# A change to a kernel

A Trainium2 kernel in raw Bass. Each change is traced through the code before it is run; then its result is given, and at the end why.

## The inputs

From the reference program:

~~~python
D_MODEL = 1024
BATCH = 1
SEQ = 1024
DEPTH = 1
HEAD_DIM = 64
N_Q_HEADS = 8
N_KV_HEADS = 2
GROUP = N_Q_HEADS // N_KV_HEADS
ATTN_WIDTH = N_Q_HEADS * HEAD_DIM
KV_WIDTH = N_KV_HEADS * HEAD_DIM
WINDOW = 128
BLOCK = 128
ROPE_THETA = 10000.0
LRU_WIDTH = D_MODEL // 2
LRU_HEADS = 8
LRU_BLOCK = LRU_WIDTH // LRU_HEADS
LRU_C = 8.0
CONV_WIDTH = 4
N_EXPERTS = 32
TOP_K = 4
D_EXPERT = D_MODEL
SWIGLU_LIMIT = 7.0
SWIGLU_ALPHA = 1.702
MOE_CHUNK = 128
NORM_EPS = 1e-6
NEG_INF = -1e30
IN_SPLITS = (ATTN_WIDTH, KV_WIDTH, KV_WIDTH, LRU_WIDTH, LRU_WIDTH, D_MODEL, D_MODEL)
IN_WIDTH = sum(IN_SPLITS)
kernel_name = "hybrid_swa_sink_rglru_moe_block"
_drawn_inputs = setup_inputs
def setup_inputs(seed: int = 0) -> dict:
    key = jax.random.key(seed)
    ks = jax.random.split(key, 24)
    f32 = jnp.float32
    nrm = lambda k, shape, scale: jax.random.normal(k, shape, f32) * scale
    a0 = jax.random.uniform(ks[9], (DEPTH, LRU_WIDTH), f32, 0.9, 0.999)
    s0 = a0 ** (1.0 / LRU_C)
    lru_lambda = jnp.log(s0) - jnp.log1p(-s0)
    return {
        "x": nrm(ks[0], (BATCH, SEQ, D_MODEL), 1.0),
        "positions": jnp.broadcast_to(jnp.arange(SEQ, dtype=jnp.int32), (BATCH, SEQ)),
        "norm_mix_g": 1.0 + nrm(ks[1], (DEPTH, D_MODEL), 0.02),
        "w_in": nrm(ks[2], (DEPTH, D_MODEL, IN_WIDTH), D_MODEL ** -0.5),
        "conv_w": nrm(ks[3], (DEPTH, CONV_WIDTH, LRU_WIDTH), CONV_WIDTH ** -0.5),
        "conv_b": nrm(ks[4], (DEPTH, LRU_WIDTH), 0.01),
        "w_rg": nrm(ks[5], (DEPTH, LRU_HEADS, LRU_BLOCK, LRU_BLOCK), LRU_BLOCK ** -0.5),
        "b_rg": nrm(ks[6], (DEPTH, LRU_WIDTH), 0.01),
        "w_ig": nrm(ks[7], (DEPTH, LRU_HEADS, LRU_BLOCK, LRU_BLOCK), LRU_BLOCK ** -0.5),
        "b_ig": nrm(ks[8], (DEPTH, LRU_WIDTH), 0.01),
        "lru_lambda": lru_lambda,
        "attn_sinks": nrm(ks[10], (DEPTH, N_Q_HEADS), 0.5),
        "w_attn_o": nrm(ks[11], (DEPTH, ATTN_WIDTH, D_MODEL), ATTN_WIDTH ** -0.5),
        "w_lru_o": nrm(ks[12], (DEPTH, LRU_WIDTH, D_MODEL), LRU_WIDTH ** -0.5),
        "w_out": nrm(ks[13], (DEPTH, D_MODEL, D_MODEL), D_MODEL ** -0.5),
        "norm_ffn_g": 1.0 + nrm(ks[14], (DEPTH, D_MODEL), 0.02),
        "w_router": nrm(ks[15], (DEPTH, D_MODEL, N_EXPERTS), D_MODEL ** -0.5),
        "b_router": nrm(ks[16], (DEPTH, N_EXPERTS), 0.01),
        "w_gate_up": nrm(ks[17], (DEPTH, N_EXPERTS, D_MODEL, 2 * D_EXPERT), D_MODEL ** -0.5),
        "b_gate_up": nrm(ks[18], (DEPTH, N_EXPERTS, 2 * D_EXPERT), 0.01),
        "w_down": nrm(ks[19], (DEPTH, N_EXPERTS, D_EXPERT, D_MODEL), D_EXPERT ** -0.5),
        "b_down": nrm(ks[20], (DEPTH, N_EXPERTS, D_MODEL), 0.01),
        "norm_final_g": 1.0 + nrm(ks[21], (D_MODEL,), 0.02),
    }
def setup_inputs(seed=0):
    import zlib
    import numpy as np
    out = dict(_drawn_inputs(seed))
    spreads = {}
    factors = {'b_rg': 22.093,
     'b_ig': 7.015,
     'attn_sinks': 8.0,
     'b_gate_up': 8.0,
     'b_down': 8.0,
     'norm_final_g': 7.556}
    for name, (base, spread) in spreads.items():
        noise = np.random.default_rng([zlib.crc32(name.encode()), seed]).standard_normal(out[name].shape)
        drawn = base * np.exp(spread * noise) if base else spread * noise
        out[name] = __import__('jax').numpy.asarray(drawn.astype(out[name].dtype))
    for name, factor in factors.items():
        out[name] = (out[name] * factor).astype(out[name].dtype)
    return out
~~~

## The kernel

This version passes the check below. Parts that the changes do not touch are left out, as marked.

~~~python
import concourse.bass as bass
from concourse import mybir
from contextlib import ExitStack
import math
SEQ, D = 1024, 1024
P = 128
NT = SEQ // P
KD = D // P
HALF = 512
N_Q, N_KV, HD = 8, 2, 64
GROUP = N_Q // N_KV
QW, KVW, LW = N_Q * HD, N_KV * HD, D // 2
LM = LW // P
CONV = 4
NE, TOPK = 32, 4
# ... lines 16 to 22 left out
UNIT = KD * HALF
SHIFT = 4
SUBS = 24
NBUF = 4
TAIL_ROWS_AT, TAIL_GU_AT, TAIL_ACT_AT, NEXT_ROWS_AT = 13, 16, 21, 20
# ... lines 28 to 33 stand in the diff
LIMIT, ALPHA = 7.0, 1.702
SIG_LIMIT = 1.0 / (1.0 + math.exp(-LIMIT * ALPHA))
# ... lines 36 to 39 left out
def hybrid_decoder_block(nc, x, positions, norm_mix_g, w_in, conv_w, conv_b, w_rg, b_rg, w_ig, b_ig,
# ... lines 41 to 61 left out
    with ctx:
        def sb(name, shape, dt=f32):
            return ctx.enter_context(nc.sbuf_tensor(name, shape, dt))
        def sem(name):
            return ctx.enter_context(nc.semaphore(name))
# ... lines 67 to 74 left out
        ring = sb("ring", [P, SLOTS * UNIT])
        at_m = next_base()
        region_m = sb("region_m", [P, LM * (SEQ + 3) + LM * SEQ])
# ... lines 78 to 81 left out
        def over(name, shape, base, col):
            return nc.alloc_sbuf_tensor_at(name, shape, f32r, offset=base + 4 * col)
# ... lines 84 to 87 left out
        def half_slot(n, count=1):
            return ring[:, n * UNIT // 2:(n + count) * UNIT // 2]
        def unit_view(ap, k):
            return ap.rearrange("p (k n) -> p k n", k=k)
        def f32r_view(name, slot_, shape):
            return nc.alloc_sbuf_tensor_at(name, [P] + shape, f32r, offset=at_ring + 4 * int(slot_ * UNIT))
        hT_hi, hT_lo = f32r_view("hT_hi", 4, [KD, SEQ]), f32r_view("hT_lo", 6, [KD, SEQ])
        lruT = unit_view(half_slot(0, 2), LM)
        wxr_sb, wyr_sb = unit_view(half_slot(0, 2), KD), unit_view(half_slot(2, 2), KD)
        wxr_lo, wyr_lo = f32r_view("wxr_lo", 0, [KD, LW]), f32r_view("wyr_lo", 1, [KD, LW])
# ... lines 98 to 104 stand in the diff
        g_lo = [f32r_view(f"g_lo{b}", 1 + 0.5 * b, [KD, 2 * P]) for b in range(2)]
        wo_sb = [unit_view(half_slot(8, 2), KD), unit_view(half_slot(10, 2), KD)]
        mask_first = sb("mask_first", [P, 2 * P])[:]
        xin = unit_view(region_m[:, 0:NT * D], NT)
        xr = unit_view(region_m[:, 0:LM * (SEQ + 3)], LM)
        xc = unit_view(region_m[:, LM * (SEQ + 3):LM * (SEQ + 3) + LM * SEQ], LM)
# ... lines 111 to 117 left out
        igate = unit_view(region_s[:, :], LM)
# ... lines 119 to 136 left out
        bd = pT.rearrange("p (g m n) -> p g m n", g=2, m=LM)
        cos, sin = (take(NT * 32).rearrange("p (t d) -> p t d", t=NT) for _ in range(2))
        squares, ang, turn = region_a[:, 0:D], unit_view(region_a[:, D:D + NT * 32], NT), unit_view(region_a[:, D + NT * 32:D + 2 * NT * 32], NT)
        a2 = prob[0].rearrange("p h k -> p (h k)")
        at[0] = 0
        sgate = [[take(HALF) for _ in range(2)] for _ in range(2)]
        def pieces(name, count, width):
# ... lines 144 to 152 stand in the diff
        m_hi = [over(f"m_hi{q}", [P, KD, P], at_s, 1536 + q * D) for q in range(2)]
        m_lo = over("m_lo", [P, KD, SEQ], at_m, 0)
        at[0] = 0
        xb = [take(D), take(D)]
# ... lines 157 to 187 left out
        wrt = sb("wrt", [P, KD, NE])
# ... lines 189 to 193 left out
        brt = sb("brt", [P, NE])
        gmix = sb("gmix", [P, KD])
        pos_i, pos_f = sb("pos_i", [P, NT], i32), sb("pos_f", [P, NT])
        freq = sb("freq", [P, HD // 2])
        convw, convb = sb("convw", [P, CONV, LM]), sb("convb", [P, LM])
        brg, big, lam = sb("brg", [P, LM]), sb("big", [P, LM]), sb("lam", [P, LM])
        clam = sb("clam", [P, 6, LM])
        sink = sb("sink", [P, N_Q])
# ... lines 202 to 210 left out
        psum = ctx.enter_context(nc.psum_tensor("psum", [P, 8 * HALF], f32))
        def bank(n, count=1):
            return psum[:, n * HALF:(n + count) * HALF]
        rows_tile_in = [sem(f"rows_tile_in{t}") for t in range(NT)]
        gmix_in, consts_in, small_built = sem("gmix_in"), sem("consts_in"), sem("small_built")
        ident_built, eps_built = sem("ident_built"), sem("eps_built")
        ssq_done, rms_done, rinv_done, xn_done, xT_done, hT_hi_done, hT_lo_done = (
            sem(n) for n in ("ssq_done", "rms_done", "rinv_done", "xn_done", "xT_done", "hT_hi_done", "hT_lo_done"))
        in_hi_done, in_lo_done = sem("in_hi_done"), sem("in_lo_done")
        wxr_in, wyr_in, wq_in, wkv_in, wao_in, wlo_in = (
# ... lines 221 to 237 stand in the diff
        wo_mm, x2_done, h2_done, h2T_mm, h2T_done, logit_mm, logit_done = (
            sem(n) for n in ("wo_mm", "x2_done", "h2_done", "h2T_mm", "h2T_done", "logit_mm", "logit_done"))
        xb_in, acc_out, h2_out = ([sem(f"{n}{q}") for q in range(2)] for n in ("xb_in", "acc_out", "h2_out"))
        gffn_in = sem("gffn_in")
        gexp_in, gexp_done, mask_done, rank_mm, slot_done, entry_built, scattered, count_mm, table_done = (
            sem(n) for n in ("gexp_in", "gexp_done", "mask_done", "rank_mm", "slot_done", "entry_built", "scattered",
# ... lines 244 to 265 left out
        N_CONST = 13
        N_BUILT = 7
        @block.sync
        def _(sp):
            def tiles(lo, hi):
                for t in range(lo, hi):
                    sp.dma_start(xin[:, t, :], x_t[t]).then_inc(rows_tile_in[t], 16)
            tiles(0, NT // 2)
# ... lines 274 to 293 stand in the diff
            sp.wait_ge(gate_mm, KD * KD - KD // 2)
            sp.dma_start(wo_sb[0], w_out_v[:, :, 0:HALF]).then_inc(wo_in[0], 16)
            sp.wait_ge(gate_mm, KD * KD)
            sp.dma_start(wo_sb[1], w_out_v[:, :, HALF:D]).then_inc(wo_in[1], 16)
            sp.wait_ge(o_mm, 16 * KD)
            def unit(i, e):
                col = (0, D, HALF, D + HALF, 0, HALF)[i]
                src = wgu_v if i < 4 else wdn_v
# ... lines 302 to 340 left out
        def _(pe):
            mm = nc.tensor.matmul
            tr = nc.tensor.transpose
            pe.wait_ge(ident_built, 1)
            def turn_x(t):
                pe.wait_ge(xn_done, t + 1)
                if t >= 2:
                    pe.wait_ge(hT_lo_done, t - 1)
# ... lines 349 to 351 left out
            def three(dst, w_hi_, w_lo_, m_hi_, m_lo_, first, final):
                mm(dst, w_hi_, m_hi_, start=first, stop=False)
# ... lines 354 to 369 stand in the diff
            for t in range(NT // 2):
                turn_x(t)
# ... lines 372 to 389 stand in the diff
                    pe.wait_ge(v_done, b)
                if b >= 3:
                    pe.wait_ge(oT_done, 2 * (b - 2))
                toks = slice(b * P, (b + 1) * P)
# ... lines 394 to 414 left out
            def scores(b, g):
# ... lines 416 to 418 left out
                for h in range(GROUP):
                    dst, q_ = bank(2 + 2 * g, 2)[:, h * 2 * P:(h + 1) * 2 * P], qT[64 * g:64 * g + 64, h, :]
# ... lines 421 to 465 left out
            for j in range(KD):
                if j >= 1:
                    pe.wait_ge(sgate_done, 4 * j)
                for k in range(KD):
                    n = j * KD + k
                    first, final = k == 0, k == KD - 1
                    hi, lo = g_hi[n % 2], g_lo[j % 2][:, k, :]
                    pe.wait_ge(gate_lo, n + 1)
                    for q in range(2):
                        cols = slice(q * P, (q + 1) * P)
# ... lines 476 to 484 left out
                else:
                    pe.wait_ge(merged_done, 2 * j)
                for k in range(GROUP):
                    for q in range(2):
                        r = (j * GROUP + k) * 2 + q
                        lo = (wao_lo, wlo_lo)[q][:, k, j * P:(j + 1) * P]
# ... lines 491 to 497 stand in the diff
            def router_T(t):
# ... lines 499 to 564 left out
            with pe.Fori(0, MAXS // 2) as pair:
                for u in range(2):
                    j = pair * 2 + u
                    with pe.If(j < total):
# ... lines 569 to 639 left out
                            tail_product(bank(3)[:, QC:2 * QC], (4, 5), acts_of).then_inc(tdown_mm, 1)
# ... lines 641 to 658 stand in the diff
            def square(t):
# ... lines 660 to 662 left out
                act.activation(rms[:, 0, t:t + 1], ssq[:, 0, t:t + 1], ACT.Sqrt, bias=eps[:], scale=1.0 / D).then_inc(rms_done, 1)
            def hT_high(t):
                act.wait_ge(xT_done, t + 1)
                act.activation(hT_hi[:, :, t * P:(t + 1) * P], bank(2 * (t % 2), 2).rearrange("p (k n) -> p k n", k=KD),
                               ACT.Copy).then_inc(hT_hi_done, 1)
            def in_high(dst, src, arrived):
                act.wait_ge(arrived, 16)
# ... lines 670 to 681 stand in the diff
                    hT_high(t - 1)
            hT_high(NT // 2 - 1)
            act.wait_ge(gmix_in, 16)
            in_high(wxr_hi, wxr_sb, wxr_in)
# ... lines 686 to 694 stand in the diff
            for n in range(4, 8):
# ... lines 696 to 723 stand in the diff
                    act.wait_ge(qkT_mm, b + 1)
                    if b >= 1:
# ... lines 726 to 733 stand in the diff
                        act.wait_ge(lru_done, LM)
                    for g in range(N_KV):
# ... lines 736 to 738 left out
                        act.activation(pT, bank(6, 2), ACT.Copy).then_inc(pT_done, 1)
# ... lines 740 to 756 left out
            def gate_high(n):
                j, k = n // KD, n % KD
                if k == 0:
                    act.wait_ge(gates_in[j % 2], 32 * (j // 2 + 1))
# ... lines 761 to 783 stand in the diff
                if j >= 1:
                    act.wait_ge(merged_done, 2 * j)
                for th in range(2):
                    for q in range(2):
                        act.activation(sgate[th][q], bank(2 * th + q), ACT.Sigmoid).then_inc(sgate_done, 1)
# ... lines 789 to 798 left out
            def wo_high(q):
                half = q // 4
                if q % 4 == 0:
                    act.wait_ge(wo_in[half], 16)
                    act.wait_ge(gate_mm, (KD * KD - KD // 2, KD * KD)[half])
                cols = slice((q % 4) * D, (q % 4 + 1) * D)
# ... lines 805 to 822 stand in the diff
                act.wait_ge(x2_done, t + 1)
# ... lines 824 to 914 left out
        def _(pool):
            g = nc.gpsimd
            steps = [0]
            def then(ins):
                steps[0] += 1
                ins.then_inc(pool_step, 1)
                pool.wait_ge(pool_step, steps[0])
# ... lines 922 to 960 left out
            tab_rows = slot_tab[0:NE * SEQ].rearrange("(n p r) w -> n p r w", p=P, r=FILL)
# ... lines 962 to 968 stand in the diff
                g.dma_start(bstage[32 * q:32 * q + 32, 0:2 * D], b_gate_up[0]).then_inc(bias_in, 16)
                g.dma_start(bstage[32 * q:32 * q + 32, 2 * D:3 * D], b_down[0]).then_inc(bias_in, 16)
            pool.wait_ge(merged_done, 2 * KD)
            g.dma_start(gffn, norm_ffn_g[0][None, :].to_broadcast([P, D])).then_inc(gffn_in, 16)
# ... lines 973 to 1064 left out
        def _(dve):
            v = nc.vector
            steps = [0]
            def then(ins):
                steps[0] += 1
                ins.then_inc(dve_step, 1)
                dve.wait_ge(dve_step, steps[0])
# ... lines 1072 to 1104 left out
            def conv(m):
                dve.wait_ge(branch_out, 5 + m)
                then(v.tensor_scalar(xc[:, m, :], xr[:, m, 3:3 + SEQ], convw[:, 3, m:m + 1], convb[:, m:m + 1], ALU.mult, ALU.add))
                for c in (2, 1, 0):
                    ins = v.scalar_tensor_tensor(out=xc[:, m, :], in0=xr[:, m, c:c + SEQ], scalar=convw[:, c, m:m + 1],
                                                 in1=xc[:, m, :], op0=ALU.mult, op1=ALU.add)
                    if c:
# ... lines 1112 to 1117 stand in the diff
            for dst, quarter in ((sin, 0.0), (cos, 0.25)):
                then(v.tensor_scalar(turn, ang, 1.0 / (2 * 3.141592653589793), quarter, ALU.mult, ALU.add))
                then(v.tensor_scalar(turn, turn, MAGIC, None, ALU.add))
                then(v.tensor_scalar(turn, turn, MAGIC, None, ALU.subtract))
                src = ang
                for c in TWO_PI_PARTS:
                    then(v.scalar_tensor_tensor(out=dst, in0=turn, scalar=-c, in1=src, op0=ALU.mult, op1=ALU.add))
                    src = dst
                pi = 3.1415925
                then(v.tensor_scalar(dst, dst, quarter * 2 * 3.141592653589793, pi, ALU.add, ALU.min))
                ins = v.tensor_scalar(dst, dst, -pi, None, ALU.max)
                if quarter:
# ... lines 1130 to 1166 stand in the diff
                if s < NT:
                    dve.wait_ge(qkv_mm, s + 1)
# ... lines 1169 to 1172 left out
                    src = psum[:, 0:nh * HD].rearrange("p (h d) -> p h d", d=HD)
# ... lines 1174 to 1177 left out
                    then(v.tensor_tensor(out=qk[:, :, 0:32], in0=ropa, in1=ropb, op=ALU.subtract))
                    v.tensor_tensor(out=ropa, in0=t2, in1=c_, op=ALU.mult)
                    then(v.tensor_tensor(out=ropb, in0=t1, in1=s_, op=ALU.mult))
# ... lines 1181 to 1192 stand in the diff
                        hs = slice(GROUP * g, GROUP * (g + 1))
# ... lines 1194 to 1211 left out
            def gate_low(n):
                j, k = n // KD, n % KD
# ... lines 1214 to 1227 stand in the diff
                if j == 0:
# ... lines 1229 to 1241 left out
            gate_low(1)
# ... lines 1243 to 1253 stand in the diff
                    mg = merged[:, j, th * HALF:(th + 1) * HALF]
                    v.tensor_tensor(out=mg, in0=sgate[th][0], in1=bank(4 + 2 * th), op=ALU.mult)
                    dve.wait_ge(o_mm, 16 * j + 14 + th + 1)
                    then(v.tensor_tensor(out=sgate[th][1], in0=sgate[th][1], in1=bank(5 + 2 * th), op=ALU.mult))
                    v.tensor_tensor(out=mg, in0=mg, in1=sgate[th][1], op=ALU.add).then_inc(merged_done, 1)
# ... lines 1259 to 1272 left out
            def place_rows(t):
# ... lines 1274 to 1279 left out
                v.scalar_tensor_tensor(out=at_slot[:, t, :], in0=iota_e[:], scalar=float(SEQ), in1=bank(7)[:, 0:NE],
                                       op0=ALU.mult, op1=ALU.add).then_inc(rank_read, 1)
                dve.wait_ge(rank_read, t + 1)
# ... lines 1283 to 1301 stand in the diff
            for t in range(NT):
                dve.wait_ge(wo_mm, t + 1)
                dve.wait_ge(xb_in[t % 2], 16 * (t // 2 + 1))
                v.tensor_tensor(out=xb[t % 2], in0=bank(2 * (t % 2), 2), in1=xb[t % 2], op=ALU.add).then_inc(x2_done, 1)
                dve.wait_ge(rms_done, NT + t + 1)
                v.reciprocal(rinv[:, 1, t:t + 1], rms[:, 1, t:t + 1]).then_inc(rinv_done, 1)
# ... lines 1308 to 1460 left out
    half = HD // 2
    freq = (_np.float32(1.0) / (_np.float32(10000.0) ** (_np.arange(0, HD, 2, dtype=_np.float32) / _np.float32(HD)))).astype(_np.float32)
# ... lines 1463 to 1469 left out
~~~

## The check

Each version is built for the chip and then run in the instruction-level simulator with its race detector on. The run must end, and the outputs must be finite and agree with the reference within bounds. A version can fail by a data race, a semaphore race, a deadlock, NaN or inf, wrong values, a read of memory that it has not written, or a refusal by the build. The simulator fills memory that was never written with NaN and refuses most reads of bytes that still belong to an earlier tile.

## Change 1, to the kernel above

~~~diff
--- before.py
+++ after.py
@@ -28,6 +28,11 @@
 ACT_T = (12, 18)
 FILL = 16
 OBUF = 3
+BRANCH = [("x", m, th) for th in range(2) for m in range(LM)]
+for q, m in enumerate((0, 2)):
+    BRANCH += [("y", q, 0)] + [(g, m_, th) for m_ in (m, m + 1) for g in ("r", "i") for th in range(2)]
+BRANCH += [("y", m, 0) for m in (2, 3)] + [("y", m, 1) for m in range(LM)]
+IN_ORDER = ("x", "y", "kv", "q")
 FAR = 4096
 NEG_INF = -1e30
 LRU_C = 8.0
@@ -98,7 +103,8 @@
         wxr_hi, wyr_hi = f32r_view("wxr_hi", 2, [KD, LW]), f32r_view("wyr_hi", 3, [KD, LW])
         wkv_sb, wkv_lo = unit_view(half_slot(4), KD), f32r_view("wkv_lo", 2, [KD, 2 * KVW])
         wkv_hi = f32r_view("wkv_hi", 2.5, [KD, 2 * KVW])
-        wq_sb, wq_lo, wq_hi = unit_view(half_slot(2, 2), KD), f32r_view("wq_lo", 1, [KD, QW]), f32r_view("wq_hi", 3, [KD, QW])
+        wq_sb = unit_view(region_m[:, 0:UNIT], KD)
+        wq_lo, wq_hi = (nc.alloc_sbuf_tensor_at(n, [P, KD, QW], f32r, offset=at_m + 4 * UNIT * q) for q, n in enumerate(("wq_lo", "wq_hi")))
         wao_sb, wlo_sb = unit_view(half_slot(4, 2), GROUP), unit_view(half_slot(6, 2), LM)
         wao_lo, wlo_lo = f32r_view("wao_lo", 2, [GROUP, D]), f32r_view("wlo_lo", 3, [LM, D])
         g_sb = [unit_view(half_slot(2 + b), KD) for b in range(2)]
@@ -144,9 +150,9 @@
             col = at[0]
             take(count * width)
             return [over(f"{name}{n}", [P, width], at_a, col + n * width)[:] for n in range(count)]
-        g_hi = pieces("g_hi", 2, 2 * P)
+        g_hi = [over(f"g_hi{n}", [P, 2 * P], at_m, 7 * SEQ + n * 2 * P)[:] for n in range(2)]
         o_hi, o_lo = pieces("o_hi", OBUF, HALF), pieces("o_lo", OBUF, HALF)
-        ow_hi = pieces("ow_hi", 2, P)
+        ow_hi = pieces("ow_hi", 2 * GROUP, P)
         bstage = half_slot(4, 2)[:, 0:3 * D]
         wo_lo = [over(f"wo_lo{q}", [P, UNIT], at_ring, (4 + q) * UNIT) for q in range(2)]
         wo_hi = [over(f"wo_hi{q}", [P, UNIT], at_ring, (6 + q) * UNIT) for q in range(2)]
@@ -221,17 +227,18 @@
             sem(n) for n in ("wxr_in", "wyr_in", "wq_in", "wkv_in", "wao_in", "wlo_in"))
         gates_in = [sem(f"gates_in{j}") for j in range(2)]
         wo_in = [sem(f"wo_in{j}") for j in range(2)]
-        bd_zero, bd_in, sin_in, sin_done, clam_exp = (sem(n) for n in ("bd_zero", "bd_in", "sin_in", "sin_done", "clam_exp"))
+        bd_zero, bd_in, sin_in, sin_done, clam_exp, clam_done = (sem(n) for n in ("bd_zero", "bd_in", "sin_in", "sin_done", "clam_exp", "clam_done"))
         branch_mm, branch_out = sem("branch_mm"), sem("branch_out")
-        conv_done, ix_done, expa_done, om_done, sqrt_done, lru_done = (
-            sem(n) for n in ("conv_done", "ix_done", "expa_done", "om_done", "sqrt_done", "lru_done"))
+        conv_done, ix_done, expa_done, om_done, sqrt_done, scan_done, gelu_done, lru_done = (
+            sem(n) for n in ("conv_done", "ix_done", "expa_done", "om_done", "sqrt_done", "scan_done", "gelu_done", "lru_done"))
         qkv_mm, rope_done, v_done, qkT_mm, qkT_done = (
             sem(n) for n in ("qkv_mm", "rope_done", "v_done", "qkT_mm", "qkT_done"))
         score_mm, score_read, negm_done, exp_done, prob_done = (
             sem(n) for n in ("score_mm", "score_read", "negm_done", "exp_done", "prob_done"))
         pT_mm, pT_done, pv_mm, oT_done = (sem(n) for n in ("pT_mm", "pT_done", "pv_mm", "oT_done"))
         gate_mm, sgate_done, merged_done = (sem(n) for n in ("gate_mm", "sgate_done", "merged_done"))
-        gate_hi, gate_lo, o_hi_done, o_lo_done, o_mm = (sem(n) for n in ("gate_hi", "gate_lo", "o_hi_done", "o_lo_done", "o_mm"))
+        gate_hi, gate_lo, o_hi_done, o_lo_done, ow_hi_done, o_mm = (
+            sem(n) for n in ("gate_hi", "gate_lo", "o_hi_done", "o_lo_done", "ow_hi_done", "o_mm"))
         wo_hi_done, wo_lo_done, m_hi_done, m_lo_done = (sem(n) for n in ("wo_hi_done", "wo_lo_done", "m_hi_done", "m_lo_done"))
         columns_done, columns_mm = sem("columns_done"), sem("columns_mm")
         bias_in, bias_done, filled = sem("bias_in"), sem("bias_done"), sem("filled")
@@ -274,20 +281,36 @@
             sp.dma_start(wxr_sb, w_in_v[:, :, OFF_XR:OFF_XR + LW]).then_inc(wxr_in, 16)
             tiles(NT // 2, NT)
             sp.dma_start(wyr_sb, w_in_v[:, :, OFF_YR:OFF_YR + LW]).then_inc(wyr_in, 16)
+            loads = [
+                (pos_i[:], positions[0].rearrange("(t p) -> p t", p=P)),
+                (freq[:], inv_freq[None, :].to_broadcast([P, HD // 2])),
+                (convb[:], conv_b[0].rearrange("(m p) -> p m", p=P)),
+                (brg[:], b_rg[0].rearrange("(m p) -> p m", p=P)),
+                (big[:], b_ig[0].rearrange("(m p) -> p m", p=P)),
+                (lam[:], lru_lambda[0].rearrange("(m p) -> p m", p=P)),
+                (sink[:], attn_sinks[0][None, :].to_broadcast([P, N_Q])),
+                (wrt[:], w_router[0].rearrange("(k p) e -> p k e", p=P)),
+                (brt[:], b_router[0][None, :].to_broadcast([P, NE])),
+            ] + [(convw[:, c, :], conv_w[0, c].rearrange("(m p) -> p m", p=P)) for c in range(CONV)]
+            assert len(loads) == N_CONST
+            with nc.allow_non_contiguous_dma("small vectors, one element per partition"):
+                for dst, src in loads:
+                    sp.dma_start(dst, src).then_inc(consts_in, 16)
             sp.wait_ge(branch_mm, 8)
             sp.dma_start(wkv_sb, w_in_v[:, :, OFF_KV:OFF_KV + 2 * KVW]).then_inc(wkv_in, 16)
-            sp.wait_ge(branch_mm, 16)
+            sp.wait_ge(scan_done, LM)
             sp.dma_start(wq_sb, w_in_v[:, :, OFF_Q:OFF_Q + QW]).then_inc(wq_in, 16)
             def gates(j):
                 for q, off in enumerate((OFF_GA, OFF_GL)):
                     sp.dma_start(g_sb[j % 2][:, :, q * P:(q + 1) * P], w_in_v[:, :, off + P * j:off + P * (j + 1)]).then_inc(gates_in[j % 2], 16)
-            sp.wait_ge(qkv_mm, NT)
+            sp.wait_ge(branch_mm, 32)
             for j in range(2):
                 gates(j)
+            sp.dma_start(wlo_sb, w_lru_o[0].rearrange("(k p) n -> p k n", p=P)).then_inc(wlo_in, 16)
+            sp.wait_ge(qkv_mm, NT)
             wao_v = w_attn_o[0].rearrange("(g h d) n -> g d h n", g=N_KV, h=GROUP)
             for g in range(N_KV):
                 sp.dma_start(wao_sb[64 * g:64 * g + 64], wao_v[g]).then_inc(wao_in, 16)
-            sp.dma_start(wlo_sb, w_lru_o[0].rearrange("(k p) n -> p k n", p=P)).then_inc(wlo_in, 16)
             for j in range(2, KD):
                 sp.wait_ge(gate_mm, KD * (j - 1))
                 gates(j)
@@ -354,16 +377,21 @@
                 mm(dst, w_hi_, m_lo_, start=False, stop=False)
                 return mm(dst, w_lo_, m_hi_, start=False, stop=final)
             def branch(n):
-                w, m, th = n // 8, n % 4, n // 4 % 2
-                hi, lo = ((wxr_hi, wxr_lo), (wyr_hi, wyr_lo))[w]
-                if m == 0 and w == 0:
-                    pe.wait_ge(hT_lo_done, 4 * (th + 1))
+                kind, m, th = BRANCH[n]
                 if n >= 4:
                     pe.wait_ge(branch_out, n - 3)
                 cols, toks = slice(m * P, (m + 1) * P), slice(th * HALF, (th + 1) * HALF)
+                if kind in ("r", "i"):
+                    if kind == "r" and th == 0:
+                        pe.wait_ge(conv_done, m + 1)
+                    mm(bank(4 + n % 4), bd[:, "ri".index(kind), m, :], xc[:, m, toks], start=True, stop=True).then_inc(branch_mm, 1)
+                    return
+                hi, lo = {"x": (wxr_hi, wxr_lo), "y": (wyr_hi, wyr_lo)}[kind]
+                if kind == "x" and m == 0:
+                    pe.wait_ge(hT_lo_done, 4 * (th + 1))
                 for k in range(KD):
-                    if n % 8 == 0:
-                        pe.wait_ge(in_lo_done, w * KD + k + 1)
+                    if m == 0 and th == 0:
+                        pe.wait_ge(in_lo_done, IN_ORDER.index(kind) * KD + k + 1)
                     last = three(bank(4 + n % 4), hi[:, k, cols], lo[:, k, cols], hT_hi[:, k, toks], hT_lo[:, k, toks],
                                  k == 0, k == KD - 1)
                 last.then_inc(branch_mm, 1)
@@ -372,18 +400,10 @@
             for t in range(NT // 2, NT):
                 branch(t - NT // 2)
                 turn_x(t)
-            for n in range(4, 16):
+            for n in range(4, len(BRANCH)):
+                if n == 8:
+                    pe.wait_ge(bd_in, 64)
                 branch(n)
-            n = 16
-            pe.wait_ge(bd_in, 64)
-            for m in range(LM):
-                pe.wait_ge(conv_done, m + 1)
-                for g in range(2):
-                    for th in range(2):
-                        pe.wait_ge(branch_out, n - 3)
-                        mm(bank(4 + n % 4), bd[:, g, m, :], xc[:, m, th * HALF:(th + 1) * HALF],
-                           start=True, stop=True).then_inc(branch_mm, 1)
-                        n += 1
             def project(b):
                 if b >= 1:
                     pe.wait_ge(rope_done, b)
@@ -491,7 +511,7 @@
                         for th in range(2):
                             p_ = 2 * r + th
                             pe.wait_ge(o_lo_done, p_ + 1)
-                            last = three(bank(4 + 2 * th + q), ow_hi[r % 2], lo, o_hi[p_ % OBUF], o_lo[p_ % OBUF],
+                            last = three(bank(4 + 2 * th + q), ow_hi[r % 8], lo, o_hi[p_ % OBUF], o_lo[p_ % OBUF],
                                          k == 0, k == GROUP - 1)
                             last.then_inc(o_mm, 1)
             pe.wait_ge(merged_done, 2 * KD)
@@ -641,18 +661,6 @@
                         pe.nop()
         @block.scalar
         def _(act):
-            loads = [
-                (pos_i[:], positions[0].rearrange("(t p) -> p t", p=P)),
-                (freq[:], inv_freq[None, :].to_broadcast([P, HD // 2])),
-                (convb[:], conv_b[0].rearrange("(m p) -> p m", p=P)),
-                (brg[:], b_rg[0].rearrange("(m p) -> p m", p=P)),
-                (big[:], b_ig[0].rearrange("(m p) -> p m", p=P)),
-                (lam[:], lru_lambda[0].rearrange("(m p) -> p m", p=P)),
-                (sink[:], attn_sinks[0][None, :].to_broadcast([P, N_Q])),
-                (wrt[:], w_router[0].rearrange("(k p) e -> p k e", p=P)),
-                (brt[:], b_router[0][None, :].to_broadcast([P, NE])),
-            ] + [(convw[:, c, :], conv_w[0, c].rearrange("(m p) -> p m", p=P)) for c in range(CONV)]
-            assert len(loads) == N_CONST
             with nc.allow_non_contiguous_dma("small vectors, one element per partition"):
                 act.dma_start(gmix[:], norm_mix_g[0].rearrange("(k p) -> p k", p=P)).then_inc(gmix_in, 16)
             act.wait_ge(eps_built, 1)
@@ -670,12 +678,14 @@
                 for k in range(KD):
                     act.activation(dst[:, k, :], src[:, k, :], ACT.Copy, scale=gmix[:, k:k + 1]).then_inc(in_hi_done, 1)
             def branch_copy(n):
-                w, th, m = n // 8, n // 4 % 2, n % 4
+                kind, m, th = BRANCH[n]
                 act.wait_ge(branch_mm, n + 1)
-                if w == 0:
-                    act.activation(xr[:, m, 3 + th * HALF:3 + (th + 1) * HALF], bank(4 + n % 4), ACT.Copy).then_inc(branch_out, 1)
+                if kind in ("r", "i"):
+                    dst = xr[:, m, 3 + th * HALF:3 + (th + 1) * HALF] if kind == "r" else igate[:, m, th * HALF:(th + 1) * HALF]
+                    act.activation(dst, bank(4 + n % 4), ACT.Sigmoid, bias=(brg if kind == "r" else big)[:, m:m + 1]).then_inc(branch_out, 1)
                 else:
-                    act.activation(lruT[:, m, th * HALF:(th + 1) * HALF], bank(4 + n % 4), ACT.Gelu_apprx_tanh).then_inc(branch_out, 1)
+                    dst = xr[:, m, 3 + th * HALF:3 + (th + 1) * HALF] if kind == "x" else lruT[:, m, th * HALF:(th + 1) * HALF]
+                    act.activation(dst, bank(4 + n % 4), ACT.Copy).then_inc(branch_out, 1)
             for t in range(NT // 2):
                 square(t)
                 if t >= 1:
@@ -686,9 +696,6 @@
             for t in range(NT // 2, NT):
                 square(t)
                 hT_high(t)
-            with nc.allow_non_contiguous_dma("small vectors, one element per partition"):
-                for dst, src in loads:
-                    act.dma_start(dst, src).then_inc(consts_in, 16)
             for n in range(4):
                 branch_copy(n)
             in_high(wyr_hi, wyr_sb, wyr_in)
@@ -696,28 +703,35 @@
                 branch_copy(n)
             act.wait_ge(clam_exp, 1)
             act.activation(clam[:, 1, :], clam[:, 0, :], ACT.Exp, scale=-1.0).then_inc(clam_exp, 1)
+            for n in range(8, 26):
+                branch_copy(n)
+            def decay(m):
+                act.wait_ge(ix_done, m + 1)
+                act.activation(xc[:, m, :], xr[:, m, 3:3 + SEQ], ACT.Exp, scale=clam[:, 5, m:m + 1]).then_inc(expa_done, 1)
+                act.wait_ge(expa_done, 2 * m + 1)
+                act.activation(xr[:, m, 3:3 + SEQ], xr[:, m, 3:3 + SEQ], ACT.Tanh, scale=clam[:, 5, m:m + 1]).then_inc(expa_done, 1)
+            act.wait_ge(clam_done, 1)
+            decay(0)
+            decay(1)
+            branch_copy(26)
+            decay(2)
+            decay(3)
+            branch_copy(27)
+            for m in range(LM):
+                act.wait_ge(om_done, m + 1)
+                act.activation(xr[:, m, 3:3 + SEQ], xr[:, m, 3:3 + SEQ], ACT.Sqrt, scale=-1.0).then_inc(sqrt_done, 1)
+            branch_copy(28)
             act.wait_ge(sin_in, 1)
             act.activation(sin, sin, ACT.Sin).then_inc(sin_done, 1)
             act.activation(cos, cos, ACT.Sin).then_inc(sin_done, 1)
+            branch_copy(29)
             in_high(wkv_hi, wkv_sb, wkv_in)
-            for n in range(8, 16):
-                branch_copy(n)
-            for n in range(16, 32):
-                m, g, th = (n - 16) // 4, (n // 2) % 2, n % 2
-                act.wait_ge(branch_mm, n + 1)
-                dst = xr[:, m, 3 + th * HALF:3 + (th + 1) * HALF] if g == 0 else igate[:, m, th * HALF:(th + 1) * HALF]
-                act.activation(dst, bank(4 + n % 4), ACT.Sigmoid, bias=(brg, big)[g][:, m:m + 1]).then_inc(branch_out, 1)
+            branch_copy(30)
+            branch_copy(31)
             in_high(wq_hi, wq_sb, wq_in)
-            def decay():
-                act.wait_ge(branch_out, 32)
-                for m in range(LM):
-                    act.wait_ge(ix_done, m + 1)
-                    act.activation(xc[:, m, :], xr[:, m, 3:3 + SEQ], ACT.Exp, scale=clam[:, 5, m:m + 1]).then_inc(expa_done, 1)
-                    act.wait_ge(expa_done, 2 * m + 1)
-                    act.activation(xr[:, m, 3:3 + SEQ], xr[:, m, 3:3 + SEQ], ACT.Tanh, scale=clam[:, 5, m:m + 1]).then_inc(expa_done, 1)
-                for m in range(LM):
-                    act.wait_ge(om_done, m + 1)
-                    act.activation(xr[:, m, 3:3 + SEQ], xr[:, m, 3:3 + SEQ], ACT.Sqrt, scale=-1.0).then_inc(sqrt_done, 1)
+            act.wait_ge(branch_out, 32)
+            for m in range(LM):
+                act.activation(lruT[:, m, :], lruT[:, m, :], ACT.Gelu_apprx_tanh).then_inc(gelu_done, 1)
             for s in range(NT + 2):
                 if 1 <= s <= NT:
                     b = s - 1
@@ -726,8 +740,6 @@
                         act.wait_ge(score_mm, 2 * b)
                     act.activation(qT, bank(6), ACT.Copy).then_inc(qkT_done, 1)
                     act.activation(kT[:, (b + 1) % 4 * P:((b + 1) % 4 + 1) * P], bank(7)[:, 0:P], ACT.Copy).then_inc(qkT_done, 1)
-                if s == 1:
-                    decay()
                 if s >= 2:
                     b = s - 2
                     if b == 0:
@@ -761,23 +773,27 @@
                 if n >= 2:
                     act.wait_ge(gate_mm, n - 1)
                 act.activation(g_hi[n % 2], g_sb[j % 2][:, k, :], ACT.Copy, scale=gmix[:, k:k + 1]).then_inc(gate_hi, 1)
+            def weight_high(r):
+                j, k, q = r // 8, r // 2 % 4, r % 2
+                if r < 2:
+                    act.wait_ge((wao_in, wlo_in)[q], (32, 16)[q])
+                if r >= 8:
+                    act.wait_ge(o_mm, 2 * (r - 8) + 2)
+                act.activation(ow_hi[r % 8], (wao_sb, wlo_sb)[q][:, k, j * P:(j + 1) * P], ACT.Copy).then_inc(ow_hi_done, 1)
             def out_high(p_):
                 r, th = p_ // 2, p_ % 2
-                j, k, q = r // 8, r // 2 % 4, r % 2
+                k, q = r // 2 % 4, r % 2
                 if p_ >= OBUF:
                     act.wait_ge(o_mm, p_ - OBUF + 1)
-                if th == 0:
-                    if r < 2:
-                        act.wait_ge((wao_in, wlo_in)[q], (32, 16)[q])
-                    if r >= 2:
-                        act.wait_ge(o_mm, 2 * r - 2)
-                    act.activation(ow_hi[r % 2], (wao_sb, wlo_sb)[q][:, k, j * P:(j + 1) * P], ACT.Copy)
                 act.activation(o_hi[p_ % OBUF], (oT, lruT)[q][:, k, th * HALF:(th + 1) * HALF], ACT.Copy).then_inc(o_hi_done, 1)
             gate_high(0)
             gate_high(1)
             for j in range(KD):
                 for k in range(2, KD):
                     gate_high(j * KD + k)
+                    weight_high(8 * j + k - 2)
+                weight_high(8 * j + 6)
+                weight_high(8 * j + 7)
                 for p_ in range(16 * j, 16 * j + OBUF):
                     out_high(p_)
                 act.wait_ge(gate_mm, KD * (j + 1))
@@ -805,18 +821,18 @@
                 act.activation(wo_hi[half][:, cols], wo_sb[half].rearrange("p k n -> p (k n)")[:, cols],
                                ACT.Copy).then_inc(wo_hi_done, 1)
             def merged_high(t):
-                if t == 0:
-                    act.wait_ge(merged_done, 2 * KD)
+                if t % 4 == 0:
+                    act.wait_ge(merged_done, 2 * KD - 1 + t // 4)
                 if t >= 2:
                     act.wait_ge(wo_mm, t - 1)
                 act.activation(m_hi[t % 2][:], merged[:, :, t * P:(t + 1) * P], ACT.Copy).then_inc(m_hi_done, 1)
             def gate_exp(t):
                 act.wait_ge(gexp_in, t + 1)
                 act.activation(gate4[:, t, :], gate4[:, t, :], ACT.Exp, accum_out=gsum[:, t:t + 1]).then_inc(gexp_done, 1)
-            for q in range(4):
-                wo_high(q)
+            wo_high(0)
+            wo_high(1)
             merged_high(0)
-            for q in range(4, 8):
+            for q in range(2, 8):
                 wo_high(q)
             merged_high(1)
             for t in range(NT):
@@ -962,7 +978,7 @@
             for n in range(NE * SEQ // (P * FILL)):
                 g.dma_start(tab_rows[n], fill[:]).then_inc(filled, 16)
             for m in range(LM):
-                pool.wait_ge(branch_out, 16 + 4 * (m + 1))
+                pool.wait_ge(branch_out, BRANCH.index(("i", m, 1)) + 1)
                 g.tensor_tensor(out=igate[:, m, :], in0=igate[:, m, :], in1=xc[:, m, :], op=ALU.mult).then_inc(ix_done, 1)
             pool.wait_ge(o_mm, 16 * KD)
             for q in range(3):
@@ -1112,6 +1128,22 @@
                         then(ins)
                     else:
                         ins.then_inc(conv_done, 1)
+            for m in range(LM):
+                conv(m)
+            dve.wait_ge(clam_exp, 2)
+            then(v.tensor_scalar(clam[:, 3, :], clam[:, 1, :], 2.0, None, ALU.add))
+            then(v.reciprocal(clam[:, 4, :], clam[:, 3, :]))
+            then(v.tensor_tensor(out=clam[:, 1, :], in0=clam[:, 1, :], in1=clam[:, 4, :], op=ALU.mult))
+            then(v.tensor_tensor(out=clam[:, 3, :], in0=clam[:, 1, :], in1=clam[:, 1, :], op=ALU.mult))
+            then(v.memset(clam[:, 4, :], 0.0))
+            for q in range(9, 0, -1):
+                then(v.scalar_tensor_tensor(out=clam[:, 4, :], in0=clam[:, 4, :], scalar=1.0 / (2 * q + 1), in1=clam[:, 3, :],
+                                            op0=ALU.add, op1=ALU.mult))
+            then(v.scalar_tensor_tensor(out=clam[:, 4, :], in0=clam[:, 4, :], scalar=1.0, in1=clam[:, 1, :], op0=ALU.add, op1=ALU.mult))
+            then(v.tensor_scalar(clam[:, 2, :], clam[:, 2, :], 0.0, -LRU_C, ALU.max, ALU.mult))
+            v.scalar_tensor_tensor(out=clam[:, 5, :], in0=clam[:, 4, :], scalar=-2.0 * LRU_C, in1=clam[:, 2, :],
+                                   op0=ALU.mult, op1=ALU.add).then_inc(clam_done, 1)
+            dve.wait_ge(clam_done, 1)
             then(v.tensor_copy(pos_f[:], pos_i[:]))
             dve.wait_ge(ssq_done, NT)
             then(v.tensor_tensor(out=ang, in0=bc(pos_f[:, :, None], [P, NT, 32]), in1=bc(freq[:, None, :], [P, NT, 32]), op=ALU.mult))
@@ -1130,37 +1162,24 @@
                     ins.then_inc(sin_in, 1)
                 else:
                     then(ins)
-            dve.wait_ge(clam_exp, 2)
-            then(v.tensor_scalar(clam[:, 3, :], clam[:, 1, :], 2.0, None, ALU.add))
-            then(v.reciprocal(clam[:, 4, :], clam[:, 3, :]))
-            then(v.tensor_tensor(out=clam[:, 1, :], in0=clam[:, 1, :], in1=clam[:, 4, :], op=ALU.mult))
-            then(v.tensor_tensor(out=clam[:, 3, :], in0=clam[:, 1, :], in1=clam[:, 1, :], op=ALU.mult))
-            then(v.memset(clam[:, 4, :], 0.0))
-            for q in range(9, 0, -1):
-                then(v.scalar_tensor_tensor(out=clam[:, 4, :], in0=clam[:, 4, :], scalar=1.0 / (2 * q + 1), in1=clam[:, 3, :],
-                                            op0=ALU.add, op1=ALU.mult))
-            then(v.scalar_tensor_tensor(out=clam[:, 4, :], in0=clam[:, 4, :], scalar=1.0, in1=clam[:, 1, :], op0=ALU.add, op1=ALU.mult))
-            then(v.tensor_scalar(clam[:, 2, :], clam[:, 2, :], 0.0, -LRU_C, ALU.max, ALU.mult))
-            then(v.scalar_tensor_tensor(out=clam[:, 5, :], in0=clam[:, 4, :], scalar=-2.0 * LRU_C, in1=clam[:, 2, :],
-                                        op0=ALU.mult, op1=ALU.add))
-            for m in range(LM):
-                conv(m)
             v.memset(kT[:, 0:P], 0.0)
             v.memset(vrow[:, 0, :], 0.0)
+            for m in range(LM):
+                dve.wait_ge(expa_done, 2 * (m + 1))
+                if m >= 1:
+                    dve.wait_ge(om_done, m)
+                then(v.tensor_tensor(out=a2, in0=xc[:, m, :], in1=xc[:, m, :], op=ALU.mult))
+                v.scalar_tensor_tensor(out=xr[:, m, 3:3 + SEQ], in0=a2, scalar=1.0, in1=xr[:, m, 3:3 + SEQ],
+                                       op0=ALU.add, op1=ALU.mult).then_inc(om_done, 1)
+            for m in range(LM):
+                dve.wait_ge(sqrt_done, m + 1)
+                then(v.tensor_tensor(out=xr[:, m, 3:3 + SEQ], in0=xr[:, m, 3:3 + SEQ], in1=igate[:, m, :], op=ALU.mult))
+                v.tensor_tensor_scan(igate[:, m, :], xc[:, m, :], xr[:, m, 3:3 + SEQ], 0.0, ALU.mult, ALU.add).then_inc(scan_done, 1)
             in_low(wkv_lo, wkv_sb, wkv_hi)
             in_low(wq_lo, wq_sb, wq_hi)
-            def decay():
-                for m in range(LM):
-                    dve.wait_ge(expa_done, 2 * (m + 1))
-                    if m >= 1:
-                        dve.wait_ge(om_done, m)
-                    then(v.tensor_tensor(out=a2, in0=xc[:, m, :], in1=xc[:, m, :], op=ALU.mult))
-                    v.scalar_tensor_tensor(out=xr[:, m, 3:3 + SEQ], in0=a2, scalar=1.0, in1=xr[:, m, 3:3 + SEQ],
-                                           op0=ALU.add, op1=ALU.mult).then_inc(om_done, 1)
-            def recur(m):
-                dve.wait_ge(sqrt_done, m + 1)
-                then(v.tensor_tensor(out=xr[:, m, 3:3 + SEQ], in0=xr[:, m, 3:3 + SEQ], in1=igate[:, m, :], op=ALU.mult))
-                then(v.tensor_tensor_scan(igate[:, m, :], xc[:, m, :], xr[:, m, 3:3 + SEQ], 0.0, ALU.mult, ALU.add))
+            def lru_out(m):
+                dve.wait_ge(gelu_done, m + 1)
+                dve.wait_ge(scan_done, m + 1)
                 v.tensor_tensor(out=lruT[:, m, :], in0=lruT[:, m, :], in1=igate[:, m, :], op=ALU.mult).then_inc(lru_done, 1)
             dve.wait_ge(sin_done, 2)
             for s in range(NT + 1):
@@ -1181,12 +1200,8 @@
                     v.tensor_tensor(out=qk[:, :, 32:64], in0=ropa, in1=ropb, op=ALU.add).then_inc(rope_done, 1)
                     v.tensor_copy(vrow[:, (s + 1) % 4, :], bank(1)[:, KVW:2 * KVW]).then_inc(v_done, 1)
                 if s == 1:
-                    decay()
-                    recur(0)
-                    recur(1)
-                if s == 2:
-                    recur(2)
-                    recur(3)
+                    for m in range(LM):
+                        lru_out(m)
                 if s >= 1:
                     b = s - 1
                     for g in range(N_KV):
@@ -1214,14 +1229,21 @@
                 dve.wait_ge(gate_hi, n + 1)
                 v.scalar_tensor_tensor(out=g_lo[j % 2][:, k, :], in0=g_sb[j % 2][:, k, :], scalar=gmix[:, k:k + 1],
                                        in1=g_hi[n % 2].bitcast(f32), op0=ALU.mult, op1=ALU.subtract).then_inc(gate_lo, 1)
+            def wo_low(q):
+                half, cols = q // 4, slice((q % 4) * D, (q % 4 + 1) * D)
+                dve.wait_ge(wo_hi_done, q + 1)
+                v.tensor_tensor(out=wo_lo[half][:, cols], in0=wo_sb[half].rearrange("p k n -> p (k n)")[:, cols],
+                                in1=wo_hi[half][:, cols].bitcast(f32), op=ALU.subtract).then_inc(wo_lo_done, 1)
+            def weight_low(r):
+                j, k, q = r // 8, r // 2 % 4, r % 2
+                cols = slice(j * P, (j + 1) * P)
+                dve.wait_ge(ow_hi_done, r + 1)
+                v.tensor_tensor(out=(wao_lo, wlo_lo)[q][:, k, cols], in0=(wao_sb, wlo_sb)[q][:, k, cols],
+                                in1=ow_hi[r % 8].bitcast(f32), op=ALU.subtract)
             def out_low(p_):
                 r, th = p_ // 2, p_ % 2
-                j, k, q = r // 8, r // 2 % 4, r % 2
+                k, q = r // 2 % 4, r % 2
                 dve.wait_ge(o_hi_done, p_ + 1)
-                if th == 0:
-                    cols = slice(j * P, (j + 1) * P)
-                    v.tensor_tensor(out=(wao_lo, wlo_lo)[q][:, k, cols], in0=(wao_sb, wlo_sb)[q][:, k, cols],
-                                    in1=ow_hi[r % 2].bitcast(f32), op=ALU.subtract)
                 v.tensor_tensor(out=o_lo[p_ % OBUF], in0=(oT, lruT)[q][:, k, th * HALF:(th + 1) * HALF],
                                 in1=o_hi[p_ % OBUF].bitcast(f32), op=ALU.subtract).then_inc(o_lo_done, 1)
             def bias_part(j):
@@ -1243,11 +1265,17 @@
             for j in range(KD):
                 for k in range(2, KD):
                     gate_low(j * KD + k)
+                    weight_low(8 * j + k - 2)
+                weight_low(8 * j + 6)
+                weight_low(8 * j + 7)
                 for p_ in range(16 * j, 16 * (j + 1)):
                     if p_ == 16 * j + 14 and j + 1 < KD:
                         gate_low((j + 1) * KD)
                         gate_low((j + 1) * KD + 1)
                     out_low(p_)
+                if j == KD - 1:
+                    wo_low(0)
+                    wo_low(1)
                 for th in range(2):
                     dve.wait_ge(o_mm, 16 * j + 12 + th + 1)
                     dve.wait_ge(sgate_done, 4 * j + 2 * th + 2)
@@ -1283,19 +1311,12 @@
                 then(v.tensor_tensor(out=oh4[:, t], in0=oh4[:, t], in1=bc(at_slot[:, t, None, :], [P, TOPK, NE]), op=ALU.mult))
                 then(v.tensor_reduce(out=slot_f[:, t, :], in_=oh4[:, t], axis=AX, op=ALU.add))
                 v.tensor_copy(slot_i[:, t, :], slot_f[:, t, :]).then_inc(slot_done, 1)
-            def wo_low(q):
-                half, cols = q // 4, slice((q % 4) * D, (q % 4 + 1) * D)
-                dve.wait_ge(wo_hi_done, q + 1)
-                v.tensor_tensor(out=wo_lo[half][:, cols], in0=wo_sb[half].rearrange("p k n -> p (k n)")[:, cols],
-                                in1=wo_hi[half][:, cols].bitcast(f32), op=ALU.subtract).then_inc(wo_lo_done, 1)
             def merged_low(t):
                 dve.wait_ge(m_hi_done, t + 1)
                 v.tensor_tensor(out=m_lo[:, :, t * P:(t + 1) * P], in0=merged[:, :, t * P:(t + 1) * P],
                                 in1=m_hi[t % 2][:].bitcast(f32), op=ALU.subtract).then_inc(m_lo_done, 1)
-            for q in range(4):
-                wo_low(q)
             merged_low(0)
-            for q in range(4, 8):
+            for q in range(2, 8):
                 wo_low(q)
             merged_low(1)
             dve.wait_ge(gffn_in, 16)
~~~

### Trace

**Step 1. The hunks in order.**
- Top: `BRANCH` (32 entries) and `IN_ORDER`.
- `wq_sb`, `wq_lo`, `wq_hi` move from ring units 1 and 3 to `region_m`.
- `g_hi` moves to `region_m` column 7168; `ow_hi` grows from 2 to 8 pieces.
- New semaphores: `clam_done`, `scan_done`, `gelu_done`, `ow_hi_done`.
- SP: issues the 13 constant loads; wq waits on `scan_done`; gates and wlo wait on `branch_mm` 32.
- PE: one loop over `BRANCH`; `ow_hi[r % 8]`.
- ACT: decay before attention, GELU deferred, `weight_high` split out, `merged_high(0)` earlier.
- Pool: `ix` thresholds.
- DVE: conv and clam first, scans before attention, `lru_out`, `weight_low`, `wo_low(0)` and `wo_low(1)` before the last merge.

**Step 2. `BRANCH`.** n=0..7 are x; 8 is y(0,0); 9..16 are r00 r01 i00 i01 r10 r11 i10 i11; 17 is y(1,0); 18..25 the same for m=2,3; 26 and 27 are y(2,0), y(3,0); 28..31 are y(m,1). That makes 32. ACT copies 0..3, 4..7, 8..25, 26, 27, 28, 29, 30, 31, all in order, so the single counter `branch_out` keeps its meaning and `pe.wait_ge(branch_out, n - 3)` frees bank `4 + n % 4`.

**Step 3. Branch operands.** For n=8, `IN_ORDER.index("y")` is 1, so PE waits `in_lo_done` 9 to 16, as before. `lruT` is unit 0, over `wxr_lo`; its first write, at n=8, waits `branch_mm` 9, after every x product.

**Step 4. Can r overwrite `xr` too early?** Conv m waits `branch_out` 5+m, which covers copies m and 4+m. r at th=0 waits `conv_done` m+1, and the copy into `xr` follows its matmul. The bias vectors reach ACT before their use: DVE's conv already needs constants from the same `consts_in` group, although the DVE wait itself is left out.

**Step 5. Is there a cycle at n=8 or n=9?** PE waits `bd_in` 64 and `conv_done` 1. DVE's conv needs `branch_out` 8, and ACT supplies copies 0..7 before its `clam_exp` wait. The first `clam_exp` increment lies in left-out DVE lines, but the printed diff does not move it behind conv. Pool's bd waits are left out as well.

**Step 6. Decay.** Pool's thresholds are 13, 17, 22 and 26, each after i(m,1) and so after both r copies. `decay(m)` waits `ix_done`, so Pool's reads of `xc` and PE's are over before Exp overwrites it; that also replaces the removed `branch_out` 32. `clam_done` covers `clam[:, 5]`. Tanh waits `expa_done` 2m+1, after Exp read `xr`; no other engine increments it.

**Step 7. Does the sqrt loop block anything DVE needs?** ACT waits `om_done`. DVE reaches the om loop after clam and the sin/cos arithmetic, which wait only on `clam_exp` 2 and `ssq_done`, not on ACT's Sin. The Sin activation waits `sin_in`, already raised by then. y products 28..31 merely wait for banks. No cycle.

**Step 8. `a2` and the sine scratch.** `a2` is `prob[0]`; `ang` and `turn` are finished on DVE by then, each `then` being waited. `bd` is `pT`, which lives beside `prob`. Offsets in lines 119 to 136 are left out; if `ang` shared bytes with bd, the unmoved waits would have to order them, and nothing printed shows such sharing.

**Step 9. wq over `xr` and `xc`.** Region width is 4·1027+4096 = 8204. `wq_sb` and `wq_lo` cover 0..4096, `wq_hi` 4096..8192. SP waits `scan_done` 4, the last readers of `xr` and `xc`. ACT writes `wq_hi` after `wq_in`. `wq_lo` is in place over `wq_sb`, elementwise. SP's order is wkv (branch 8), wq, then branch 32, and none needs q first.

**Step 10. Banks after the branches.** The q projection needs `in_lo_done` for q, which follows ACT's copy 31 and `in_high(wq_hi...)`; so the transposes into banks 6 and 7 come after the last branch copy.

**Step 11. Ring reuse.** Gates land in unit 1 (`wyr_lo`) and wlo in unit 3 (`wyr_hi`) after `branch_mm` 32, past all y products. `wq` no longer occupies either. wao in unit 2 keeps `qkv_mm` 8.

**Step 12. GELU and `lru_out`.** GELU waits `branch_out` 32; `lru_out` waits `gelu_done` and `scan_done`; ACT's first attention step with `s >= 2` still waits `lru_done` 4, which covers the `igate` reads.

**Step 13. `g_hi` at 7168..7680.** It lies on `wq_hi`, dead once every projection is done; ACT writes after its attention loop, which took `qkT_mm` 8. If `merged` occupies `region_m` (its line is left out), `merged[:, 7, 0:512]` shares these bytes. That write waits `o_mm` 125 at j=7, after gate product 64 on PE, and DVE's own `gate_low(63)` precedes it.

**Step 14. `ow_hi`.** Takes become 2048+1536+1536+1024 = 6144 columns against 5888; the region's size is left out. The first write follows `gate_high(2)`, whose wait on `gate_mm` 1 implies `gate_lo` 1, hence both PE and DVE are out of attention. For r=8 the wait is `o_mm` 2, for r=15 16, for r=63 112: each is the second product of r-8. `weight_low(r-8)` preceded the `o_lo_done` that those products waited for. At j=1, `gate_high(10)` already needs `gate_mm` 9, so PE is past the first output group; no deadlock.

**Step 15. `weight_low` has no increment.** PE sees it through the next `out_low` increment on DVE; the Trainium skill's PSUM page calls the Vector queue strict FIFO, and its increments fire on completion. The old code's low part also preceded that increment, but the finish order is what carries it.

**Step 16. Tail.** DVE's `wo_low(0)` and `wo_low(1)` wait `wo_hi_done` 2, and ACT reaches those copies after all `out_high`, which need no merge of j=7. Unit 4 is free at `gate_mm` 60 (hT_hi k=0..3). `merged_high(0)` waits `merged_done` 15, meaning tokens 0..511 of j=7; t=1 to 3 stay in that half, and t=4 waits 16. `m_hi` lies in `region_s`; DVE is past `out_low(127)` and ACT past every `out_high` at 15, so any `oT` there is dead.

**Step 17. Weighing.** No printed line yields a fault. The riskiest new access is ACT's and SP's write of wq over `xr`/`xc`, closed by `sp.wait_ge(scan_done, LM)`; next is `g_hi` in `region_m`. What remains open is hidden layout: `region_a`'s width and overlays. The forecast is a pass.

Verdict before the run: it passes the check (chance of passing: 82 in 100).

### Result

The version passed the check. It also gave the right result on a Trainium2 chip.

## Why change 1 passed

A near version failed with a data race:

~~~text
RaceCondition: Single-core race (core 0)
READ(ring) without proper synchronization with prior op WRITE(ring) which is Activation instruction #83, but this READ is only synchronized with Activation instructions through #82.
Prior Instruction I-4820 : ACT Activation wait:S[branch_mm]>=29 out=[dt.float32@ring_set+512:[[32768, 128], [1, 512]]] in=[dt.float32@psum_set+2048:[[4096, 128], [1, 512]], 0, 1, 0] func=ActivationFunctionType.Copy  update:S[branch_out]++1
Current Instruction I-4848 : ACT Activation out=[dt.float32@ring_set:[[32768, 128], [1, 1024]]] in=[dt.float32@ring_set:[[32768, 128], [1, 1024]], 0, 1, 0] func=ActivationFunctionType.Gelu_apprx_tanh  update:S[gelu_done]++1
~~~

From that version to this one (the hunks that bear on the fault; 5 others are left out):

~~~diff
--- before.py
+++ after.py
@@ -730,4 +730,5 @@
             branch_copy(31)
             in_high(wq_hi, wq_sb, wq_in)
+            act.wait_ge(branch_out, 32)
             for m in range(LM):
                 act.activation(lruT[:, m, :], lruT[:, m, :], ACT.Gelu_apprx_tanh).then_inc(gelu_done, 1)
~~~

The easiest place to break is the deferred GELU. `branch_copy` now only copies the y products into `lruT`, and ACT later runs `act.activation(lruT[:, m, :], lruT[:, m, :], ACT.Gelu_apprx_tanh)` over the same bytes. Writer and reader are both on ACT, yet queue order alone does not cover the read. `act.wait_ge(branch_out, 32)` does: all 32 copies increment `branch_out`, so the value 32 means every write has finished.

The near version lacked that line. Its message names I-4820, a Copy that waits `branch_mm` at 29. That is n=28, y(0,1), whose output is columns 512 to 1023 of `ring`. I-4848 is the GELU for m=0, reading columns 0 to 1023. The read was synchronized with Activation instructions only through #82, and the write was #83. The added wait is the one difference printed, and it stands between this pair; the 5 other hunks are left out as not bearing on the fault.

The rule comes from the message: an ACT read of bytes an earlier ACT instruction wrote needs a semaphore wait or an explicit drain covering that write. The Trainium skill's VectorE page agrees in kind, reporting a ScalarE accumulator output read stale as the next operation's `scale`. The near version on a chip: not run. In the kernel before the change, GELU read PSUM directly and wrote `lruT` once, so there was no such pair.

The trace in hindsight. The forecast was right. Step 12 decided it with "GELU waits `branch_out` 32", but never said that the wait orders ACT's own copies before ACT's own reads. Step 17 then ranked wq over `xr`/`xc` and `g_hi` as riskiest and passed over this pair.

Step 7 is false in "which wait only on `clam_exp` 2 and `ssq_done`": that stretch also has `dve.wait_ge(clam_done, 1)` and the `dve_step` waits inside `then`. Both are raised by DVE itself, so its finding of no cycle stands.

Steps 4, 5, 8, 13, 14 and 16 rested partly on left-out lines: the constants wait, the first `clam_exp` increment and bd waits, the scratch overlays, the place of `merged`, the width of `region_a`, and `oT`. The pass settles these for the simulator run.

To carry over. When a change splits one activation into a copy to SBUF and a later in-place activation on the same engine, check for a wait on the copies' semaphore that reaches the last copy the read covers.
